# A change to a kernel

A Trainium2 kernel in Tile. Each change is traced through the code before it is run; then its result is given, and at the end why.

## The inputs

From the reference program:

~~~python
D_MODEL = 1024
BATCH = 1
SEQ = 512
DEPTH = 2
GRID_W = 64
CTX_LEN = 256
A_GROUPS = 4
A_GROUP_DIM = 128
A_WIDTH = A_GROUPS * A_GROUP_DIM
B_WIDTH = 512
CONV_WIDTH = 31
CONV_PAD = (CONV_WIDTH - 1) // 2
AB_IN = A_WIDTH + 2 * B_WIDTH
AB_MIX = A_WIDTH + B_WIDTH
C_HEADS = 4
C_KV_HEADS = 2
C_GROUP = C_HEADS // C_KV_HEADS
C_HEAD_DIM = 128
C_WIDTH = C_HEADS * C_HEAD_DIM
C_KV_WIDTH = C_KV_HEADS * C_HEAD_DIM
D_HEADS = 4
D_NOPE = 128
D_ROPE = 64
D_V = 128
Q_LORA = 384
KV_LORA = 256
D_WIDTH = D_HEADS * D_V
CD_IN = C_WIDTH + 2 * C_KV_WIDTH + Q_LORA + KV_LORA + D_ROPE
CD_SPLITS = [C_WIDTH, C_WIDTH + C_KV_WIDTH, C_WIDTH + 2 * C_KV_WIDTH,
             C_WIDTH + 2 * C_KV_WIDTH + Q_LORA, C_WIDTH + 2 * C_KV_WIDTH + Q_LORA + KV_LORA]
CD_MIX = C_WIDTH + D_WIDTH
Q_BLOCK = 128
ROPE_THETA = 10000.0
N_GROUPS = 4
EXPERTS_PER_GROUP = 8
N_EXPERTS = N_GROUPS * EXPERTS_PER_GROUP
TOP_K = 2
EXPERT_FF = 512
EXPERT_BLOCK = 128
N_MOD = 6
RMS_EPS = 1e-6
~~~

The reference program's inputs, by name, type and shape:

~~~text
x: float32 [1, 512, 1024]
c: float32 [1, 1024]
ctx: float32 [1, 256, 1024]
c_ctx: float32 [1024]
mod_w: float32 [2, 1024, 6144]
mod_b: float32 [2, 6144]
norm_mix_g: float32 [2, 1024]
norm_ffn_g: float32 [2, 1024]
w_in_ab: float32 [1, 1024, 1536]
conv_w: float32 [1, 31, 512]
conv_b: float32 [1, 512]
conv_norm_g: float32 [1, 512]
w_out_ab: float32 [1, 1024, 1024]
w_in_cd: float32 [1, 1024, 1728]
q_norm_g: float32 [1, 128]
k_norm_g: float32 [1, 128]
cq_norm_g: float32 [1, 384]
ckv_norm_g: float32 [1, 256]
w_uq: float32 [1, 384, 768]
w_ukv: float32 [1, 256, 1024]
w_out_cd: float32 [1, 1024, 1024]
router_grp_w: float32 [2, 1024, 4]
router_grp_b: float32 [2, 4]
router_exp_w: float32 [2, 1024, 32]
router_exp_b: float32 [2, 32]
exp_w_gate: float32 [2, 32, 1024, 512]
exp_w_up: float32 [2, 32, 1024, 512]
exp_w_down: float32 [2, 32, 512, 1024]
final_norm_g: float32 [1024]
~~~

## The kernel

This version passes the check below. Parts that the changes do not touch are left out, as marked.

~~~python
import math
from contextlib import ExitStack
import concourse.bass as bass
import concourse.tile as tile
from concourse import mybir
F32 = mybir.dt.float32
F32R = mybir.dt.float32r
BF = mybir.dt.bfloat16
I32 = mybir.dt.int32
AF = mybir.ActivationFunctionType
ALU = mybir.AluOpType
AX = mybir.AxisListType
PSUM = bass.MemoryType.PSUM
P = 128
D = 1024
KD = D // P
NX = 512
NC_ = 256
NT = NX + NC_
EPS = 1e-6
FF = 512
NE = 32
SEG = ((0, NX), (NX, NC_))
# ... lines 24 to 27 left out
C_TOK = 57
C_G4 = 63
C_E8 = 67
C_ODD = 75
C_BLK = 83
C_TKL = 95
C_Q0 = 55
# ... lines 35 to 40 stand in the diff
    def __getattr__(self, name):
        f = getattr(self.eng, name)
        def run(*a, **k):
            i = f(*a, **k)
            self.tc.keep_in_program_order(i)
            return i
        return run
class Kern:
    def __init__(self, ctx, tc, A, out):
        self.ctx, self.tc, self.nc, self.A, self.out = ctx, tc, tc.nc, A, out
        self.n = 0
        self.dbg = None
        self.bg = []
        self.manual = False
        self.turn, self.whole, self.fixed = 7, True, False
    def nm(self, s):
        self.n += 1
        return f"{s}_{self.n}"
    def ps(self, hold=False):
        self.turn += not hold
        if self.whole and not hold and self.turn % 8 == 0:
            return self.bank()
        return self.psum.tile([P, 512], F32, name=self.nm("ps"), tag="ps")
    def bank(self):
        return self.psg.tile([P, 512], F32, name=self.nm("psg"), tag="psg")
    def split(self, pool, src, shape, tag, eng="v", lo_tag=None, dep=None):
        nc = self.nc
        hi = pool.tile(list(shape), F32R, name=self.nm("hi"), tag=tag)
        lo = pool.tile(list(shape), F32R, name=self.nm("lo"), tag=lo_tag or tag)
        i = nc.scalar.activation(hi, src, AF.Copy)
        if dep is not None:
            self.after(i, dep.ins.name)
        if eng == "v":
            nc.vector.tensor_tensor(lo, src, hi, op=ALU.subtract)
# ... lines 75 to 83 left out
    def mm3(self, outs, lhs, rhss, start, stop):
        T = Pinned(self.tc, self.nc.tensor) if self.fixed else self.nc.tensor
        lh, ll = lhs
        n = len(outs)
        for o, (rh, rl) in zip(outs, rhss):
            T.matmul(o, lh, rh, start=start, stop=False)
        for o, (rh, rl) in zip(outs, rhss):
            T.matmul(o, lh, rl, start=False, stop=False)
        for o, (rh, rl) in zip(outs, rhss):
            T.matmul(o, ll, rh, start=False, stop=stop)
    def setup(self):
        nc, tc, A = self.nc, self.tc, self.A
        E = self.ctx.enter_context
        self.const = E(tc.tile_pool(name="const", bufs=1))
        self.psum = E(tc.tile_pool(name="psum", bufs=7, space=PSUM))
        self.psg = E(tc.tile_pool(name="psg", bufs=1, space=PSUM))
        c = self.const
        self.cc = c.tile([P, KD, 2], F32, name="cc")
        nc.sync.dma_start(out=self.cc, in_=A["cc"])
        self.XT = []
        for k in range(KD):
            t = c.tile([P, NT], F32, name=f"xt{k}")
            self.XT.append(t)
        for k in range(KD):
            nc.sync.dma_start(out=self.XT[k], in_=A["xT"][k])
        self.cols = c.tile([P, NCOL], F32, name="cols")
        nc.sync.dma_start(out=self.cols, in_=A["cols"])
# ... lines 111 to 121 left out
        self.cst = c.tile([P, NCST], F32, name="cst")
        self.ident = self.cst[:, K_ID:K_ID + P]
# ... lines 124 to 126 left out
        dp = self.ctx.enter_context(tc.tile_pool(name="dram", bufs=1, space=bass.MemoryType.DRAM))
        self.h2d = [dp.tile([NT + 1, D], F32, name="h2d0"), dp.tile([NX + 1, D], F32, name="h2d1")]
        self.yd = [dp.tile([2 * NT, D], F32, name="yd0"), dp.tile([2 * NX, D], F32, name="yd1")]
# ... lines 130 to 133 left out
        for _ in self.mod_vec_g(*a):
# ... lines 135 to 138 left out
        held, po = [], None
# ... lines 140 to 154 left out
    def mod_mm(self, po, w, k, nt, pin=False):
# ... lines 156 to 163 left out
    def mod_fin(self, po, l, v, t0, nt, dep=None):
# ... lines 165 to 175 left out
        po = self.ps(True)
# ... lines 177 to 193 left out
    def rstd_g(self, pool, tag, src, segs, dim, more=0):
# ... lines 195 to 211 left out
        for _ in range(more):
# ... lines 213 to 229 left out
        for _ in range(n):
# ... lines 231 to 236 left out
    def norm_split(self, pool, tag, r, a, sh, segs, ks=range(KD), hp=None, htag=None):
        nc = self.nc
        n = segs[-1][0] + segs[-1][1]
        H, todo = [], []
        for k in [*ks, None]:
            if k is not None:
                t = pool.tile([P, n], F32, name=self.nm("nt"), tag=tag)
                hi = (hp or pool).tile([P, n], F32R, name=self.nm("hh"), tag=htag or tag)
# ... lines 245 to 252 left out
            if k is not None:
                todo = [(lo, t, slice(o, o + w), sh[:, k, v:v + 1], hi) for v, (o, w) in enumerate(segs)]
        return H
    def add_gated(self, m, ps, o, w, g, v):
        x = self.XT[m][:, o:o + w]
        self.nc.vector.scalar_tensor_tensor(x, ps[:, :w], g[:, m, v:v + 1], x, op0=ALU.mult, op1=ALU.add)
    def out_proj(self, *a):
        for _ in self.out_proj_g(*a):
# ... lines 261 to 278 left out
    def phase_a(self):
        nc, tc, A = self.nc, self.tc, self.A
        rt = ExitStack()
        rtp = rt.enter_context(tc.tile_pool(name="rtA", bufs=8, side="right"))
        stg = rt.enter_context(tc.tile_pool(name="stgA", bufs=4, side="right"))
        wsp = rt.enter_context(tc.tile_pool(name="wspA", bufs=6, side="right"))
        with ExitStack() as es:
            E = es.enter_context
# ... lines 287 to 293 left out
            H = []
# ... lines 295 to 382 left out
            pa = []
# ... lines 384 to 386 left out
                    x = act.tile([P, NT], F32, name=self.nm("pa"), tag="a3")
# ... lines 388 to 392 left out
            CX, CC = [], []
            for t in range(4):
                CX.append(rtp.tile([P, 516], F32, name=self.nm("tx"), tag="rt"))
                nc.sync.dma_start(out=CX[t], in_=A["dftx"][t])
            for t in range(2):
                CC.append(act.tile([P, 512], F32, name=self.nm("tc"), tag="a3"))
                nc.sync.dma_start(out=CC[t], in_=A["dftt"][t])
            Y, U = [], []
# ... lines 401 to 414 left out
            mid = [self.ps(True) for _ in range(2)]
            for po, ts, n, tab in ((mid[0], range(4), 258, CX), (mid[1], range(4, 6), 256, CC)):
                fourier([(po[32 * g:32 * g + 1], 0, g, slice(64, 65)) for g in range(4)], ts, n, tab)
            half = slice(0, 64), slice(64, P)
# ... lines 419 to 444 left out
            og = self.out_proj_g(stg, wsp, "w_out", range(4), Y, SEG, self.mod[0, 2], 0)
# ... lines 446 to 458 left out
            src = cv
# ... lines 460 to 494 left out
    def phase_c(self, pss):
        self.turn = 2
        nc, tc, A = self.nc, self.tc, self.A
        V, S, T = nc.vector, nc.scalar, nc.tensor
        rt = ExitStack()
        rtp = rt.enter_context(tc.tile_pool(name="rtC", bufs=8, side="right"))
        stg = rt.enter_context(tc.tile_pool(name="stgC", bufs=3, side="right"))
        wsp = rt.enter_context(tc.tile_pool(name="wspC", bufs=6, side="right"))
        with ExitStack() as es:
            E = es.enter_context
            pool = lambda n, b: E(tc.tile_pool(name=n, bufs=b, reuse_waits="tile"))
# ... lines 506 to 511 left out
                raw = stg.tile([P, n], F32, name=self.nm("wc"), tag="stg")
# ... lines 513 to 516 left out
            ahead = {i: wload("w_cd", i * D, (KD, P), self.squared) for i in order[:1]}
# ... lines 518 to 528 left out
            H = self.norm_split(a3, "a3", r, a1, self.mod[1, 0], SEG)
# ... lines 530 to 604 left out
            def trans_unit(u):
# ... lines 606 to 611 left out
                for b in range(2):
                    po = self.ps()
                    for j in range(3):
                        kt = 3 * b + j
# ... lines 616 to 620 left out
            def value_unit(u):
                hv, out, qh = u["half"], u["out"], u["qt"] // 2
                if qh == 0:
                    op, ot = u["pool"]
# ... lines 625 to 634 left out
            def units(q, k, vs, vc, scale, out, pool, **rope):
                us, half = [], None
                for qt in range(4):
                    if qt % 2 == 0:
                        half = {}
# ... lines 640 to 715 left out
            def mla_qr(hp):
# ... lines 717 to 720 left out
                for i in range(2):
                    own, other = slice(64 * i, 64 * i + 64), slice(64 - 64 * i, 128 - 64 * i)
# ... lines 723 to 781 left out
    def moe(self, l, segs, outp, rt, last=False):
        self.turn = 7 - l
        nc, tc, A = self.nc, self.tc, self.A
        V, S, T, G = nc.vector, nc.scalar, nc.tensor, nc.gpsimd
        n = segs[-1][0] + segs[-1][1]
        nt = n // P
        nv = len(segs)
        sh2, gate = self.mod[l, 3], self.mod[l, 5]
        h2d, yd = self.h2d[l], self.yd[l]
        vt = lambda t_: 0 if t_ < NX // P else 1
        with ExitStack() as es:
            E = es.enter_context
            ring = E(tc.tile_pool(name=f"ring{l}", bufs=7, reuse_waits="tile"))
            wp = E(tc.tile_pool(name=f"moep{l}", bufs=1, reuse_waits="tile"))
            shared = [None]
            def slot(w=4096, dt=F32):
                return ring.tile([P, w], dt, name=self.nm("ring"), tag="ring")
            def keep(shape, dt=F32, tag=None, bufs=1, q=0):
                nm = self.nm("mk")
                if tag is None:
                    return wp.tile([P] + list(shape), dt, name=nm, tag=nm)
                if shared[0] is not None:
                    if (tag, q) not in shared[0]:
                        shared[0][tag, q] = wk.tile([P] + list(shape), dt, name=nm, tag=tag, bufs=bufs)
                    return shared[0][tag, q]
                return wk.tile([P] + list(shape), dt, name=nm, tag=tag, bufs=bufs)
# ... lines 808 to 817 left out
            hs = slot()
            off = [0]
            sm = lambda *shape: carve(hs, off, *shape)
            a2 = self.mod_scale(l, 4, C_FFNG)
            zb = keep([256], BF)
            V.memset(zb, 0.0)
# ... lines 824 to 832 stand in the diff
            idb = self.ident[:, None, :].to_broadcast([P, KD, P])
            cb = sm(nv, 36)
            sm0 = off[0]
            ssum, sqb, qv = sm(n), sm(n), sm(nv, 36)
            rwa, rws = [], []
            for v in range(nv):
                rwa.append(sm(KD, 36))
            sm1 = off[0]
            for v in range(nv):
                rws.append(sm(KD, 36))
                V.tensor_tensor(rwa[v], rw, bck(a2[:, :, v], 36), op=ALU.mult)
                V.tensor_tensor(rws[v], rw, bck(sh2[:, :, v], 36), op=ALU.mult)
            da, dsh = [None] * nv, [None] * nv
            def diag(X, dst, col):
                X.tensor_tensor(dst, idb, bck(col, P), op=ALU.mult)
            def logit_shift():
                pcb = self.ps()
                for v in range(nv):
                    q = qv[:, v, :]
                    V.tensor_reduce(q, rws[v].rearrange("p k e -> p e k"), axis=AX.X, op=ALU.add)
                    V.tensor_tensor(q, q, rb, op=ALU.add)
                    T.matmul(pcb[:, 36 * v:36 * v + 36], self.ones, q, start=True, stop=True)
                V.tensor_copy(cb.rearrange("p v c -> p (v c)"), pcb[:, :36 * nv])
                off[0] = sm1
# ... lines 857 to 873 stand in the diff
                    next(lg_, None)
            pG = self.ps(True)
            T.matmul(pG[:, :37 * nt], zb[:, 0:P], zb[:, :37 * nt], start=True, stop=False)
            G3 = pG[:, :37 * nt].rearrange("p (t c) -> p t c", c=37)
            def stats(k):
                for t_ in range(nt):
                    T.matmul(G3[:, t_, 0:36], self.XT[k][:, P * t_:P * t_ + P], rwa[vt(t_)][:, k, :], start=False, stop=False)
                if k == 0:
                    S.activation(ssum, self.XT[k][:, :n], AF.Square)
# ... lines 883 to 887 left out
            for _ in outp():
                if m:
                    stats(m - 1)
                m += 1
                if m == 3:
                    load(6 if nv == 2 else 5)
                    logit_shift()
# ... lines 895 to 907 stand in the diff
                G.memset(xs, 0.0)
                G.memset(xg, 0.0)
            stats(KD - 1)
            if nv == 2:
                load(1)
            self.exp_set()
            shr = [keep([D], tag="xt", bufs=2) for _ in range(nv if nv == 2 else 0)]
            def shift_rows(v, hh):
                po = self.ps()
                T.matmul(po, self.ones, dsh[v][:, 4 * hh:4 * hh + 4, :].rearrange("p k c -> p (k c)"), start=True, stop=True)
# ... lines 918 to 924 stand in the diff
                    for q in range(4):
                        k = 4 * hh + q
                        if nv == 1:
                            T.transpose(po[:, P * q:P * q + P], self.XT[k][:, P * t_:P * t_ + P], self.ident)
                        else:
                            T.matmul(po[:, P * q:P * q + P], self.XT[k][:, P * t_:P * t_ + P], da[vt(t_)][:, k, :], start=True, stop=True)
                    pos_.append(po)
                tms[t_] = (tm, pos_, [])
            def evac(t_, hh, X):
                tm, pos_, done = tms[t_]
                cs_ = slice(512 * hh, 512 * hh + 512)
# ... lines 936 to 1002 left out
            og = sm(nt, 4)
# ... lines 1004 to 1025 left out
            RH = keep([2, nt, 192], BF)
# ... lines 1027 to 1076 left out
            for q in range(2):
                x = keep([nt, P], BF, tag="Sx", bufs=2)
                for t_ in range(nt):
                    V.tensor_scalar(x[:, t_, :], iota, pos[:, nt * q + t_:nt * q + t_ + 1], None, op0=ALU.is_equal)
                oh.append(x)
            V.tensor_tensor(rs, rk, ck, op=ALU.subtract)
            def placed(c):
                po = self.ps()
                for q in range(2):
                    for t_ in range(nt):
                        T.matmul(po[:, :c.stop - c.start], oh[q][:, t_, :], RH[:, q, t_, c], start=t_ == 0 and q == 0, stop=t_ == nt - 1 and q == 1)
                return po
# ... lines 1089 to 1102 stand in the diff
                eng[0] = nc.sync
            G.memset(RH[:, 0, :, 160:192], 0.0)
            G.tensor_scalar(RH[:, 1, :, 160:192], O[:, 1], float(n), None, op0=ALU.mult)
            ge = sm(nt, 4)
            V.tensor_tensor(ge, Gl, bc(gm, 4), op=ALU.subtract)
            S.activation(ge, ge, AF.Exp)
            ex = sm(nt)
            V.tensor_tensor(ex, m2, m1, op=ALU.subtract)
            S.activation(ex, ex, AF.Exp)
            gs = sm(nt)
# ... lines 1113 to 1126 left out
            pb = placed(slice(64, 192))
            tb = keep([32])
            V.tensor_reduce(tb, third(pb[:, 0:96]), axis=AX.X, op=ALU.add)
            def out_rows(dst, ids, choice):
                x = sm(ids.shape[-1])
                V.tensor_scalar(x, ids, 0.0, 8192.0, op0=ALU.is_lt, op1=ALU.mult)
                V.tensor_tensor(x, x, ids, op=ALU.add)
                V.tensor_tensor(dst, x, choice, op=ALU.add)
# ... lines 1135 to 1140 stand in the diff
                    pw = self.ps()
                    T.matmul(pw[:, :32], self.cst[:, K_PRM + P * q:K_PRM + P * q + P], tb, start=True, stop=True)
                    V.tensor_copy(wd[:, q], pw[:, :32])
            cnt = keep([32])
            V.tensor_copy(cnt, pc[:, :32])
            nbf = keep([4, 32])
            ov = keep([32])
            V.tensor_tensor(ov, cnt, capf, op=ALU.subtract)
            bm = keep([32, 12], tag="S")
            V.tensor_tensor(bm, ov[:, :, None].to_broadcast([P, 32, 12]), ccol(C_BLK, 12, 32), op=ALU.is_gt)
            V.tensor_reduce(nbf[:, 0], bm, axis=AX.X, op=ALU.add)
            V.tensor_tensor(nbf[:, 1], cnt, capf, op=ALU.min)
            V.tensor_scalar(nbf[:, 1], nbf[:, 1], 64.0, None, op0=ALU.is_gt)
            two = lambda q: nbf[:, q].rearrange("p (a b) -> p a b", b=2)
# ... lines 1155 to 1161 stand in the diff
            V, S, T, G = nc.vector, nc.scalar, Pinned(tc, nc.tensor), nc.gpsimd
            self.whole = False
            rsk = rs.rearrange("p (k t) -> p k t", k=2)
            def spill_ids(cur, c):
                pq = self.ps()
                for q in range(2):
                    d = rsk[:, q]
                    if cur is not None:
                        d = keep([nt], tag="rd")
                        V.tensor_scalar(d, rsk[:, q], cur, None, op0=ALU.subtract)
                    x = keep([nt, P], BF, tag="Sx", bufs=2)
                    V.tensor_tensor(x, self.cst[:, K_I64:K_I64 + P][:, None, :].to_broadcast([P, nt, P]), bc(d, P), op=ALU.is_equal)
                    for t_ in range(nt):
                        r_ = RH[:, q, t_, :][:, c]
                        T.matmul(pq[:, :r_.shape[-1]], x[:, t_, :], r_, start=q == 0 and t_ == 0, stop=q == 1 and t_ == nt - 1)
                return pq
            def spill_cols(f, i, pq, w):
                V.tensor_reduce(f[:, 0], pq[:, 0:2 * w].rearrange("p (h e) -> p e h", h=2), axis=AX.X, op=ALU.add)
                V.tensor_copy(i[:, 0], f[:, 0])
                V.tensor_scalar(f[:, 0], f[:, 0], -1.0, None, op0=ALU.add)
                V.tensor_reduce(f[:, 1], third(pq[:, 2 * w:5 * w]), axis=AX.X, op=ALU.add)
                V.tensor_scalar(f[:, 2], f[:, 0], 0.0, 8192.0, op0=ALU.is_lt, op1=ALU.mult)
                V.tensor_tensor(f[:, 2], f[:, 2], f[:, 0], op=ALU.add)
                V.tensor_tensor(i[:, 1], f[:, 2], pq[:, 5 * w:6 * w], op=ALU.add)
# ... lines 1186 to 1195 stand in the diff
                xt = keep([KD, np_], tag=tag, bufs=bufs)
                for hh in range(2):
                    po = self.ps()
                    for q in range(4):
                        k = 4 * hh + q
                        T.transpose(po[:, np_ * q:np_ * q + np_], src[rows, P * k:P * k + P], self.ident[rows, rows])
                    dst = xt[:, 4 * hh:4 * hh + 4, :]
                    sv = po[:, :4 * np_].rearrange("p (q c) -> p q c", q=4)
                    if nv == 1:
                        for q in range(4):
                            k = 4 * hh + q
                            if hh:
                                V.tensor_scalar(xt[:, k, :], po[:, np_ * q:np_ * q + np_], a2[:, k, 0:1], sh2[:, k, 0:1], op0=ALU.mult, op1=ALU.add)
                            else:
                                S.activation(xt[:, k, :], po[:, np_ * q:np_ * q + np_], AF.Identity, bias=sh2[:, k, 0:1], scale=a2[:, k, 0:1])
                    elif hh:
                        V.tensor_copy(dst, sv)
# ... lines 1213 to 1248 stand in the diff
                    d, p = dst[64 * i:64 * i + 64, 512 * dh:512 * dh + 512], pd[64 * dh:64 * dh + 64, :]
                    if add:
                        V.tensor_tensor(d, p, d, op=ALU.add)
                    else:
                        S.activation(d, p, AF.Copy)
            def combine(ms, yh, yl, sel):
                for m in ms:
                    pss = [self.ps() for _ in segs]
                    for z, y in enumerate((yh, yl)):
                        for p, (o, w) in zip(pss, segs):
                            T.matmul(p[:, :w], y(m), sel(m)[:, o:o + w], start=z == 0, stop=z == 1)
                    for v, (p, (o, w)) in enumerate(zip(pss, segs)):
                        self.add_gated(m, p, o, w, gate, v)
            def spill_gather(e, ids):
                G.indirect_dma_start(
                    out=xs[half(e % 2)], out_offset=None, in_=h2d,
                    in_offset=bass.IndirectOffsetOnAxis(ap=ids[0:64], axis=0),
                    bounds_check=n, oob_is_err=False)
            def spill_sel(so, h, idc):
                V.tensor_scalar(so[h], self.cst[h, K_IOTA:K_IOTA + n], idc[h], None, op0=ALU.is_equal)
# ... lines 1269 to 1275 stand in the diff
                    S.activation(ys[half(e % 2), cs_], p, AF.Copy)
                scatter(ys[half(e % 2)], rows[0:64])
            def spill_split(e, parts, yh, yl):
                for cs_, p in parts:
                    S.activation(yh[half(e % 2), cs_], p, AF.Copy)
                for cs_, p in parts:
                    V.tensor_tensor(yl[half(e % 2), cs_], p, yh[half(e % 2), cs_], op=ALU.subtract)
            def clear(i, *ts):
                for t in ts:
                    G.memset(t[half(i)].bitcast(F32), 0.0)
            def spill_combine(h, so, yh, yl):
                combine(range(KD), lambda m: yh[h, P * m:P * m + P], lambda m: yl[h, P * m:P * m + P], lambda m: so[h, :])
            def scatter(y, rows):
                G.indirect_dma_start(
                    out=yd, out_offset=bass.IndirectOffsetOnAxis(ap=rows, axis=0), in_=y, in_offset=None,
                    bounds_check=2 * n - 1, oob_is_err=False)
            def spill_rest(e, W, blocks, ys, direct):
# ... lines 1293 to 1295 left out
                with tc.For_i(0, blocks, 1):
                    V.tensor_scalar(cur, cur, 64.0, None, op0=ALU.add)
                    pq = spill_ids(cur, slice(e, 192, 32))
                    io, ii = keep([3, 1], tag="rio"), keep([2, 1], I32, tag="rii")
                    spill_cols(io, ii, pq, 1)
                    spill_gather(e, ii[:, 0])
                    if not direct:
                        spill_sel(so, half(e % 2), io[:, 0])
                    parts = spill_block(W, e, io[:, 1])
                    if direct:
                        spill_store(e, parts, ys[0], ii[:, 1])
# ... lines 1307 to 1318 stand in the diff
                for p, (o, w) in zip(pss, segs):
                    T.matmul(p[:, :w], self.ones, self.eps.to_broadcast([P, w]), start=True, stop=False)
# ... lines 1321 to 1335 stand in the diff
                V.tensor_tensor(sqs[7], sqs[7], sqs[6], op=ALU.add)
                total(1)
                total(3)
                total(5)
                total(7, True)
                if not last:
                    po = self.ps(True)
                    for k in range(KD):
                        self.mod_mm(po, early[k], k, KD, pin=True)
                    self.held = po
                return pss
            def finish(r):
# ... lines 1348 to 1351 left out
                rb = self.rstd_fin(ring, "ring", r, segs, D)
                for m in range(KD):
                    o = res[m]
                    if m in (3, 6):
                        G.tensor_tensor(o, o, rb, op=ALU.mult)
                    else:
                        V.scalar_tensor_tensor(o, self.XT[m][:, :n], self.cols[:, C_FING + m:C_FING + m + 1], rb, op0=ALU.mult, op1=ALU.mult)
                    nc.sync.dma_start(out=self.out[m], in_=o)
            half = lambda i: slice(64 * i, 64 * i + 64)
# ... lines 1361 to 1377 stand in the diff
                        for i in range(2):
                            e = 2 * pr_ + i
                            spill_gather(e, si[:, 0, e:e + 1])
                            if not direct:
                                clear(i, *ys)
                                spill_sel(so, half(i), sf[:, 0, e:e + 1])
                        for i in range(2):
                            e = 2 * pr_ + i
                            with tc.If(rs_[i] > 0):
                                parts = spill_block(Ws[i], e, sf[:, 1, e:e + 1])
                                if direct:
                                    spill_store(e, parts, ys[0], si[:, 1, e:e + 1])
                                else:
                                    spill_split(e, parts, *ys)
                        if not direct:
                            spill_combine(slice(0, P), so, *ys)
                        for i in range(2):
# ... lines 1395 to 1466 stand in the diff
                finish(r)
            self.whole = True
            return r
def layout(i):
    import numpy as np
    f = lambda a: np.ascontiguousarray(np.asarray(a))
    kp = lambda w: np.asarray(w).reshape(KD, P, -1)
    A = {}
# ... lines 1475 to 1482 left out
    cols = np.zeros((P, NCOL), np.float32)
# ... lines 1484 to 1497 left out
    cst = np.zeros((P, NCST), np.float32)
# ... lines 1499 to 1512 left out
    W = np.asarray(i["w_in_cd"])[0]
# ... lines 1514 to 1547 left out
    gu = np.concatenate([g, u], 6)
    turn = np.arange(NE).reshape(4, 4, 2).transpose(1, 0, 2).reshape(NE)
# ... lines 1550 to 1584 left out
    A = {n: nc.dram_tensor(n, a.shape, mybir.dt.from_np(a.dtype), kind="ExternalInput").ap() for n, a in arrays.items()}
# ... lines 1586 to 1591 left out
~~~

## The check

Each version is built for the chip and then run in the instruction-level simulator with its race detector on. The run must end, and the outputs must be finite and agree with the reference within bounds. A version can fail by a data race, a semaphore race, a deadlock, NaN or inf, wrong values, a read of memory that it has not written, or a refusal by the build. The simulator fills memory that was never written with NaN and refuses most reads of bytes that still belong to an earlier tile. Tile gives a tile its slot at its first write; tiles of one tag take their slots in the order in which the code first writes them, while other ready work may be reordered; a deadlock over slots is found when the kernel is built.

## Change 1, to the kernel above

~~~diff
--- before.py
+++ after.py
@@ -35,6 +35,7 @@
 NCOL = 101
 K_ID, K_IOTA, K_TRI, K_PRM, K_I64 = 0, 128, 896, 1024, 1280
 NCST = 1408
+ORDER = (0, 2, 1, 3, 4, 6, 5, 8, 7, 9, 12, 13, 10, 11, 14, 15)
 class Pinned:
     def __init__(self, tc, eng):
         self.tc, self.eng = tc, eng
@@ -824,9 +825,6 @@
             iota = keep([P], BF)
             V.tensor_copy(iota, self.cst[:, K_IOTA:K_IOTA + P])
             nc.sync.dma_start(out=h2d[0:1, :].rearrange("o (p c) -> (o p) c", c=P), in_=zb[0:8].bitcast(F32))
-            for a in range(2 * nt):
-                nc.sync.dma_start(out=yd[P * a:P * a + P, :].rearrange("p (b c) -> p b c", c=P),
-                                  in_=zb.bitcast(F32)[:, None, :].to_broadcast([P, KD, P]))
             rw, rb = sm(KD, 36), sm(36)
             nc.sync.dma_start(out=hs[:, 0:36 * (KD + 1)], in_=A["rw"][l])
             bck = lambda ap, w: ap[:, :, None].to_broadcast([P, KD, w])
@@ -857,17 +855,21 @@
                 if nv == 2:
                     da[0] = sm(KD, P)
                     diag(G, da[0], a2[:, :, 0])
-            lq, spare = [], []
+            lq, spare, taken = [], [], []
             eng = [nc.sync]
             pin = tc.keep_in_program_order
             def load_parts():
-                for e in range(0, NE, 2):
-                    for src in (A["gu"][l, e, 0], A["gu"][l, e, 1], A["gu"][l, e + 1, 0], A["gu"][l, e + 1, 1], A["dn"][l, e], A["dn"][l, e + 1]):
-                        a = slot() if len(lq) % 8 != 6 else spare[0].tile([P, 4096], F32, name=self.nm("ring"), tag="ring")
-                        for c in ((slice(0, 2048), slice(2048, 4096)) if len(lq) >= 3 * NE - 3 else (slice(0, 4096),)):
-                            pin(eng[0].dma_start(out=a[:, c], in_=src[:, c]))
-                        lq.append(a)
-                        yield
+                gu = lambda p, i, h: A["gu"][l, 2 * ORDER[p] + i, h]
+                dn = lambda p, i: A["dn"][l, 2 * ORDER[p] + i]
+                todo = [gu(0, 0, 0)]
+                for p in range(16):
+                    todo += [gu(p, 0, 1), gu(p, 1, 0), dn(p, 0), gu(p, 1, 1), dn(p, 1)] + ([gu(p + 1, 0, 0)] if p < 15 else [])
+                for src in todo:
+                    a = slot() if len(lq) % 8 != 6 or taken else spare[0].tile([P, 4096], F32, name=self.nm("ring"), tag="ring")
+                    for c in ((slice(0, 2048), slice(2048, 4096)) if len(lq) >= 3 * NE - 3 else (slice(0, 4096),)):
+                        pin(eng[0].dma_start(out=a[:, c], in_=src[:, c]))
+                    lq.append(a)
+                    yield
             lg_ = load_parts()
             def load(k):
                 for _ in range(k):
@@ -895,13 +897,13 @@
             rt.close()
             spare.append(E(tc.tile_pool(name=f"ringx{l}", bufs=1, reuse_waits="tile")))
             wk = E(tc.tile_pool(name=f"moew{l}", bufs=1, reuse_waits="tile"))
-            xg = wk.tile([P, D], F32, name="xg", tag="xg")
+            xg = wk.tile([P, D], F32, name="xg")
             xs = wk.tile([P, D], F32, name="xs")
-            hb = wk.tile([P, D], F32, name="hb")
+            hb = wk.tile([P, 2, 2, P], F32, name="hb")
             k3 = lambda t: t.rearrange("p (k c) -> p k c", k=KD)
             V, S, T, G = (Pinned(tc, e) for e in (nc.vector, nc.scalar, nc.tensor, nc.gpsimd))
             if nv == 2:
-                da[1], dsh[0], dsh[1] = (k3(t) for t in (xg, xs, hb))
+                da[1], dsh[0], dsh[1] = (k3(t) for t in (xg, xs, keep([D], tag="y3", bufs=3)))
                 for t, c in ((dsh[0], sh2[:, :, 0]), (dsh[1], sh2[:, :, 1]), (da[1], a2[:, :, 1])):
                     diag(G, t, c)
             else:
@@ -918,7 +920,7 @@
                 return lambda: S.activation(shr[v][:, 512 * hh:512 * hh + 512], po, AF.Copy)
             tms = {}
             def token_major(t_):
-                tm = hb if t_ % 3 == 2 else keep([D], tag="y3", bufs=2)
+                tm = keep([D], tag="y3", bufs=3)
                 pos_ = []
                 for hh in range(2):
                     po = self.ps()
@@ -1089,14 +1091,16 @@
             pb = placed(slice(0, 64))
             idf, idi = keep([16]), keep([16], I32)
             V.tensor_reduce(idf, pb[:, 0:64].rearrange("p (h a b) -> p a h b", h=2, b=2), axis=AX.XY, op=ALU.add)
-            V.tensor_copy(idi, idf)
+            pad = sm(16)
+            V.tensor_scalar(pad, idf, 0.5, 8192.0, op0=ALU.is_lt, op1=ALU.mult)
+            V.tensor_tensor(idi, pad, idf, op=ALU.add)
             V.tensor_scalar(idf, idf, -1.0, None, op0=ALU.add)
             def gather(pr_):
                 return G.indirect_dma_start(
                     out=xg, out_offset=None, in_=h2d,
                     in_offset=bass.IndirectOffsetOnAxis(ap=idi[:, pr_:pr_ + 1], axis=0),
                     bounds_check=n, oob_is_err=False)
-            gather(0)
+            gather(ORDER[0])
             if nv == 1:
                 eng[0] = G
                 load(2)
@@ -1135,6 +1139,13 @@
             chc, yrow = keep([16]), keep([16], I32)
             V.tensor_reduce(chc, pb[:, 96:128].rearrange("p (a b) -> p a b", b=2), axis=AX.X, op=ALU.add)
             out_rows(yrow, idf, chc)
+            back, bf = keep([2, nt], I32), [sm(nt), sm(nt)]
+            V.tensor_tensor(bf[0], og[:, :, 0], og[:, :, 1], op=ALU.add)
+            V.tensor_scalar(bf[0], bf[0], -8192.0, 8191.0, op0=ALU.mult, op1=ALU.add)
+            V.tensor_tensor(bf[1], self.cols[:, C_TOK:C_TOK + nt], self.cols[:, C_TKL:C_TKL + nt], op=ALU.add)
+            V.tensor_tensor(bf[0], bf[0], bf[1], op=ALU.add)
+            V.tensor_copy(back[:, 0], bf[0])
+            V.tensor_scalar(back[:, 1], bf[0], float(n), None, op0=ALU.add)
             wd = keep([2, 32])
             def slot_weights():
                 for q in range(2):
@@ -1155,7 +1166,8 @@
             V.tensor_reduce(nbf[:, 3, 0:16], two(0), axis=AX.X, op=ALU.add)
             V.tensor_reduce(nbf[:, 2, 0:16], two(1), axis=AX.X, op=ALU.add)
             V.tensor_tensor(nbf[:, 2, 0:16], nbf[:, 2, 0:16], nbf[:, 3, 0:16], op=ALU.add)
-            V.tensor_copy(nbf[:, 2:4, 16:32], nbf[:, 2:4, 0:16])
+            for p, r_ in enumerate(ORDER):
+                G.tensor_copy(nbf[0:1, 2:4, 16 + p:17 + p], nbf[0:1, 2:4, r_:r_ + 1])
             nbi = keep([4, 32], I32)
             V.tensor_copy(nbi, nbf)
             G.memset(hs[:, 0:1], 0.0)
@@ -1186,10 +1198,9 @@
             sf, si = keep([3, 32]), keep([2, 32], I32)
             def spill_table():
                 spill_cols(sf, si, spill_ids(None, slice(0, 192)), 32)
-            def weights(e):
-                b, i = 6 * (e // 2), e % 2
-                return ([g.rearrange("p (k c f) -> p k c f", k=4, c=2) for g in lq[b + 2 * i:b + 2 * i + 2]],
-                        lq[b + 4 + i].rearrange("p (k d) -> p k d", k=4))
+            def weights(p):
+                return [(lambda h, i=i: lq[6 * p + 2 * i + h * (1 + i)].rearrange("p (k c f) -> p k c f", k=4, c=2),
+                         lambda i=i: lq[6 * p + 3 + 2 * i].rearrange("p (k d) -> p k d", k=4)) for i in range(2)]
             spills = []
             def xpose(src, rows, tag, bufs):
                 np_ = rows.stop - rows.start
@@ -1213,36 +1224,32 @@
                     else:
                         S.activation(dst, sv, AF.Copy)
                 return xt
-            def gate_up(W, xt, s, wcol, mid=None, bank=None, tag=""):
-                po = (bank or self.ps)()
-                for k in range(KD):
-                    if mid and k == KD // 2:
-                        mid()
+            def gate_up(po, W, xt, s, ks):
+                for k in ks:
                     for c in range(2):
-                        T.matmul(po[64 * c:64 * c + 64, :], xt[:, k, s], W[0][k // 4][:, k % 4, c, :], start=k == 0, stop=k == KD - 1)
-                sg = keep([256], tag="sg")
-                S.activation(sg, po[:, :256], AF.Silu)
-                h = [hb[:, P * b:P * b + P] for b in ((6, 7) if tag else (0, 1))]
+                        T.matmul(po[64 * c:64 * c + 64, :], xt[:, k, s], W[0](k // 4)[:, k % 4, c, :], start=k == 0, stop=k == KD - 1)
+            def gated(po, wcol):
+                h = hb[:, 0]
+                S.activation(h.rearrange("p b c -> p (b c)"), po[:, :256], AF.Silu)
                 for b in range(2):
-                    cs_ = slice(P * b, P * b + P)
-                    V.scalar_tensor_tensor(h[b], sg[:, cs_], wcol, po[:, 256 + P * b:384 + P * b], op0=ALU.mult, op1=ALU.mult)
+                    V.scalar_tensor_tensor(h[:, b], h[:, b], wcol, po[:, 256 + P * b:384 + P * b], op0=ALU.mult, op1=ALU.mult)
                 return h
-            def turned(h, tag=""):
-                ht = []
+            def turned(h):
                 for b in range(2):
                     po = self.ps()
-                    T.transpose(po[:, :P], h[b], self.ident)
-                    ht.append(keep([P], tag=f"ot{b}") if tag == "o" else hb[:, P * (2 + 2 * int(tag) + b):P * (3 + 2 * int(tag) + b)])
-                    S.activation(ht[b], po[:, :P], AF.Copy)
-                return ht
-            def down(W, ht, mid=None):
+                    T.transpose(po[:, :P], h[:, b], self.ident)
+                    S.activation(hb[:, 1, b], po[:, :P], AF.Copy)
+                return [hb[:, 1, b] for b in range(2)]
+            def extra(W, xt, s, wcol):
+                po = self.ps()
+                gate_up(po, W, xt, s, range(KD))
+                return down(W, turned(gated(po, wcol)))
+            def down(W, ht):
                 pd = self.ps()
                 for j, kt in enumerate((0, 2, 1, 3)):
-                    if mid and j == 2:
-                        mid()
                     for dh in range(2):
                         T.matmul(pd[64 * dh:64 * dh + 64, :], ht[kt % 2][:, 64 * (kt // 2):64 * (kt // 2) + 64],
-                                 W[1][:, kt, 512 * dh:512 * dh + 512], start=j == 0, stop=j == 3)
+                                 W[1]()[:, kt, 512 * dh:512 * dh + 512], start=j == 0, stop=j == 3)
                 return pd
             def place(dst, i, pd, add=True):
                 for dh in range(2):
@@ -1269,7 +1276,7 @@
             def spill_block(W, e, wc):
                 i = e % 2
                 xt = xpose(xs, half(i), "xto", 1)
-                pd = down(W, turned(gate_up(W, xt, slice(0, 64), wc, tag="o"), "o"))
+                pd = extra(W, xt, slice(0, 64), wc)
                 return [(slice(512 * dh, 512 * dh + 512), pd[64 * dh:64 * dh + 64, :]) for dh in range(2)]
             def spill_store(e, parts, ys, rows):
                 for cs_, p in parts:
@@ -1307,12 +1314,6 @@
                     else:
                         spill_split(e, parts, *ys)
                         spill_combine(half(e % 2), so, *ys)
-            def fetched(m):
-                pss_ = [self.ps() for _ in segs]
-                for t_ in range(nt):
-                    o = P * t_ - segs[vt(t_)][0]
-                    T.matmul(pss_[vt(t_)][:, o:o + P], fy[t_][:, P * m:P * m + P], self.ident, start=o == 0, stop=False)
-                return pss_
             def token_rstd():
                 sqs = [t[:, n * q:n * q + n] for t in (slot(), slot()) for q in range(4)]
                 pss = [self.bank()] + [self.ps(True) for _ in segs[1:]]
@@ -1321,15 +1322,8 @@
                 def total(k, stop=False):
                     for p, (o, w) in zip(pss, segs):
                         T.matmul(p[:, :w], self.ones, sqs[k][:, o:o + w], start=False, stop=stop)
-                yh, yl, sel = pend
-                ahead = fetched(0)
                 for m in range(KD):
-                    pss_, ahead = ahead, fetched(m + 1) if m + 1 < KD else None
-                    for z, y in enumerate((yh, yl)):
-                        for p, (o, w) in zip(pss_, segs):
-                            T.matmul(p[:, :w], y(m), sel(m)[:, o:o + w], start=False, stop=z == 1)
-                    for v, (p, (o, w)) in enumerate(zip(pss_, segs)):
-                        self.add_gated(m, p, o, w, gate, v)
+                    combine([m], *pend)
                     self.squared = S.activation(sqs[m], self.XT[m][:, :n], AF.Square)
                     if m in (1, 3, 5):
                         G.tensor_tensor(sqs[m], sqs[m], sqs[m - 1], op=ALU.add)
@@ -1361,17 +1355,16 @@
             def value(q, e, hi):
                 kw = dict(min_val=0, max_val=hi) if hi else {}
                 return nc.values_load(nbi[0:1, q, e:e + 1], **kw)
-            def overflow(pr_, Ws, xt, y, ys, direct):
+            def overflow(pos_, pr_, Ws, xt, y, ys, direct):
                 shared[0] = {}
-                if pr_ % 8 == 0:
-                    spills[:] = nc.values_load_multi_w_load_instructions(nbi[0:1, 2, pr_:pr_ + 8])[1]
-                with tc.If(spills[pr_ % 8] > 0, label=f"ov{l}_{pr_}"):
+                if pos_ % 8 == 0:
+                    spills[:] = nc.values_load_multi_w_load_instructions(nbi[0:1, 2, 16 + pos_:24 + pos_])[1]
+                with tc.If(spills[pos_ % 8] > 0, label=f"ov{l}_{pr_}"):
                     tc.mark_branch_hint_location(f"sp{l}_{pr_}", "LikelyTaken", [mybir.EngineType.PE])
                     for i in range(2):
                         e = 2 * pr_ + i
                         with tc.If(value(1, e, None) > 0):
-                            h = gate_up(Ws[i], xt, half(1 - i), wd[:, 1 - i, e:e + 1], tag="o")
-                            place(y, 1 - i, down(Ws[i], turned(h, "o")), False)
+                            place(y, 1 - i, extra(Ws[i], xt, half(1 - i), wd[:, 1 - i, e:e + 1]), i == 1)
                     with tc.If(value(3, pr_, None) > 0, label=f"sp{l}_{pr_}"):
                         rs_ = [value(0, 2 * pr_ + i, 12) for i in range(2)]
                         so = None if direct else keep([n], F32R, tag="S")
@@ -1395,72 +1388,105 @@
                             with tc.If(rs_[i] > 1):
                                 spill_rest(2 * pr_ + i, Ws[i], rs_[i] - 1, ys, direct)
                 shared[0] = None
-            xts = {0: xpose(xg, slice(0, P), "xt", 2)}
-            gather(1)
+            def read_back(t_):
+                v = stage[0][:, 2048 * (t_ % 2):2048 * (t_ % 2) + 2048].rearrange("p (q c) -> p q c", q=2)
+                for q in range(2):
+                    G.memset(v[:, q], 0.0)
+                    G.indirect_dma_start(
+                        out=v[:, q], out_offset=None, in_=yd,
+                        in_offset=bass.IndirectOffsetOnAxis(ap=back[:, q, t_:t_ + 1], axis=0),
+                        bounds_check=2 * n - 1, oob_is_err=False)
+            def merge(t_):
+                v = stage[0][:, 2048 * (t_ % 2):2048 * (t_ % 2) + 2048].rearrange("p (q c) -> p q c", q=2)
+                V.tensor_tensor(v[:, 0], v[:, 0], v[:, 1], op=ALU.add)
+                for hh in range(2):
+                    po = self.ps()
+                    for q in range(4):
+                        T.transpose(po[:, P * q:P * q + P], v[:, 0, P * (4 * hh + q):P * (4 * hh + q) + P], self.ident)
+                    for q in range(4):
+                        k = 4 * hh + q
+                        x = self.XT[k][:, P * t_:P * t_ + P]
+                        V.scalar_tensor_tensor(x, po[:, P * q:P * q + P], gate[:, k, vt(t_):vt(t_) + 1], x, op0=ALU.mult, op1=ALU.add)
+                if t_ + 2 < nt:
+                    read_back(t_ + 2)
+            mc = lambda m: slice(P * m, P * m + P)
+            xt = xpose(xg, slice(0, P), "xt", 2)
+            gather(ORDER[1])
             load(1)
-            fy = []
-            def fetch_rows(j):
-                a = slot()
-                v = a.rearrange("p (t q c) -> p t q c", t=2, q=2)
-                for t_ in range(2):
+            pend, stage = None, []
+            other = self.ps(True)
+            pa = self.bank()
+            gate_up(pa, weights(0)[0], xt, half(0), range(4))
+            slot_weights()
+            for p, r_ in enumerate(ORDER):
+                direct = r_ % 4 < 2
+                y = keep([D], tag="y3", bufs=3)
+                ys = [xs] if direct else [keep([D], F32R, tag="y3", bufs=3) for _ in range(2)]
+                G.memset(y[64:128], 0.0)
+                W = weights(p)
+                tc.mark_branch_hint_location(f"ov{l}_{r_}", "LikelyTaken", [mybir.EngineType.PE])
+                if p == 12:
+                    stage.append(spare[0].tile([P, 4096], F32, name=self.nm("ring"), tag="ring"))
+                    for t_ in range(2):
+                        read_back(t_)
+                gate_up(pa, W[0], xt, half(0), range(4, KD))
+                h = gated(pa, wd[:, 0, 2 * r_:2 * r_ + 1])
+                if p > 12 and 2 * (p - 13) < nt:
+                    merge(2 * (p - 13))
+                gate_up(other, W[1], xt, half(1), range(2))
+                ht = turned(h)
+                if p == 0:
+                    spill_table()
+                if pend:
+                    combine(range(4), *pend)
+                gate_up(other, W[1], xt, half(1), range(2, 4))
+                if pend:
+                    combine(range(4, KD), *pend)
+                place(y, 0, down(W[0], ht), False)
+                overflow(p, r_, W, xt, y, ys, direct)
+                load(4)
+                if p == 15 and not last:
+                    early = []
                     for q in range(2):
-                        o = n * q + P * (2 * j + t_)
-                        pin(nc.sync.dma_start(out=v[:, t_, q], in_=yd[o:o + P, :]))
-                    V.tensor_tensor(v[:, t_, 0], v[:, t_, 0], v[:, t_, 1], op=ALU.add)
-                    fy.append(v[:, t_, 0])
-            for pr_ in range(16):
-                direct = pr_ < 15
-                y = keep([D], tag="y3", bufs=2)
-                ys = [xs] if direct else [keep([D], F32R, tag="y3", bufs=2), keep([D], F32R, tag="xg")]
-                G.memset(y, 0.0)
-                if pr_:
+                        a = slot()
+                        for j in range(2):
+                            pin(nc.sync.dma_start(out=a[:, 2048 * j:2048 * j + 2048].rearrange("p (k n) -> p k n", k=2), in_=A["modw"][1, 2, 2 * q + j]))
+                        early += [a[:, D * k:D * k + D] for k in range(4)]
+                gate_up(other, W[1], xt, half(1), range(4, 6))
+                own = xt
+                if p < 15:
+                    xt = xpose(xg, slice(0, P), "xt", 2)
+                    if p < 14:
+                        gather(ORDER[p + 2])
+                gate_up(other, W[1], own, half(1), range(6, KD))
+                if p == 11:
+                    taken.append(1)
+                else:
                     load(1)
-                W = [weights(2 * pr_ + i) for i in range(2)]
-                wcol = lambda i: wd[:, i, 2 * pr_ + i:2 * pr_ + i + 1]
-                ht = [None] * 2
-                def turn(i, h, also=None):
-                    def run():
-                        ht[i] = turned(h, str(i))
-                        if also:
-                            also()
-                    return run
-                h = gate_up(W[0], xts[pr_], half(0), wcol(0), None if pr_ else slot_weights, self.bank)
-                tc.mark_branch_hint_location(f"ov{l}_{pr_}", "LikelyTaken", [mybir.EngineType.PE])
-                h = gate_up(W[1], xts[pr_], half(1), wcol(1), turn(0, h, None if pr_ else spill_table))
-                if not direct:
-                    for j in range(2):
-                        fetch_rows(j)
-                overflow(pr_, W, xts[pr_], y, ys, direct)
-                load(4)
-                if not direct:
-                    if nt > 4:
-                        fetch_rows(2)
-                    if not last:
-                        early = []
-                        for q in range(2):
-                            a = slot()
-                            for j in range(2):
-                                pin(nc.sync.dma_start(out=a[:, 2048 * j:2048 * j + 2048].rearrange("p (k n) -> p k n", k=2), in_=A["modw"][1, 2, 2 * q + j]))
-                            early += [a[:, D * k:D * k + D] for k in range(4)]
-                pd = down(W[0], ht[0], turn(1, h))
+                h = gated(other, wd[:, 1, 2 * r_ + 1:2 * r_ + 2])
+                if p > 12 and 2 * (p - 13) + 1 < nt:
+                    merge(2 * (p - 13) + 1)
+                if p < 15:
+                    pa = self.bank()
+                    nw = weights(p + 1)[0]
+                    gate_up(pa, nw, xt, half(0), range(2))
+                ht = turned(h)
+                if p < 15:
+                    gate_up(pa, nw, xt, half(0), range(2, 4))
+                place(y, 1, down(W[1], ht))
                 load(1)
-                if pr_ + 1 < 16:
-                    xts[pr_ + 1] = xpose(xg, slice(0, P), "xt", 2)
-                    if pr_ + 2 < 16:
-                        gather(pr_ + 2)
-                place(y, 0, pd)
-                place(y, 1, down(W[1], ht[1]))
                 if direct:
-                    scatter(y, yrow[:, pr_:pr_ + 1])
-            yh, yl = ys
-            for q in range(2):
-                cs_ = slice(512 * q, 512 * q + 512)
-                S.activation(yh[:, cs_], y[:, cs_], AF.Copy)
-                V.tensor_tensor(yl[:, cs_], y[:, cs_], yh[:, cs_], op=ALU.subtract)
-            sel = keep([n], F32R, tag="S")
-            V.tensor_scalar(sel, self.cst[:, K_IOTA:K_IOTA + n], idf[:, 15:16], None, op0=ALU.is_equal)
-            mc = lambda m: slice(P * m, P * m + P)
-            pend = (lambda m: yh[:, mc(m)], lambda m: yl[:, mc(m)], lambda m: sel)
+                    scatter(y, yrow[:, r_:r_ + 1])
+                    pend = None
+                    continue
+                yh, yl = ys
+                for q in range(2):
+                    cs_ = slice(512 * q, 512 * q + 512)
+                    S.activation(yh[:, cs_], y[:, cs_], AF.Copy)
+                    V.tensor_tensor(yl[:, cs_], y[:, cs_], yh[:, cs_], op=ALU.subtract)
+                sel = keep([n], F32R, tag="S")
+                V.tensor_scalar(sel, self.cst[:, K_IOTA:K_IOTA + n], idf[:, r_:r_ + 1], None, op0=ALU.is_equal)
+                pend = ((lambda m, a=yh: a[:, mc(m)]), (lambda m, a=yl: a[:, mc(m)]), (lambda m, a=sel: a))
             self.exp_set()
             r = token_rstd()
             if last:
~~~

### Trace

1. The hunks, in the diff's order.
 - `ORDER`: a new permutation of the 16 expert pairs.
 - The `yd` zeroing loop of `2 * nt` DMAs is removed.
 - `load_parts`: new weight order, `taken`, and the `len(lq) % 8 != 6 or taken` choice of slot.
 - `xg` loses its tag, `hb` becomes [P,2,2,128], `dsh[1]` and `tm` move to tag `y3` with bufs=3.
 - `idi` gets `pad`; the first gather uses `ORDER[0]`.
 - `back`, `bf`: row indices for reading `yd`.
 - `nbf[:, 2:4, 16:32]`: one full copy becomes sixteen GpSimd copies on partition 0.
 - `weights`, `gate_up`, `gated`, `turned`, `extra`, `down`: split up, with `hb` as buffer.
 - `token_rstd` uses `combine([m], *pend)`; `fetched` is gone.
 - `overflow` takes a position; `read_back` and `merge` are new; the main loop is rewritten with PSUM tiles `pa` and `other`.

2. Do the weight indices match the new load order? `todo` for pair p gives 6p: gu(0,0), 6p+1: gu(0,1), 6p+2: gu(1,0), 6p+3: dn(0), 6p+4: gu(1,1), 6p+5: dn(1). `lq[6 * p + 2 * i + h * (1 + i)]` gives 0, 1 for i=0 and 2, 4 for i=1. `lq[6 * p + 3 + 2 * i]` gives 3 and 5. p=15 ends at 95, and 96 tiles are listed. The indices agree.

3. Can `stage` collide with a weight in the single `spare` slot? Spare indices are 6, 14, ..., 70, then 78. Taking 6+1+1 = 8 loads before the loop for `nv == 2` and 6 per trip, p=11 begins at 74; `load(4)` makes 78; `taken.append(1)` replaces one load; the final `load(1)` creates index 78, now through `slot()`. Index 70 = 6·11+4 is used in p=11, and `stage` is first written in p=12. For `nv == 1` the loads are 5+2+1 = 8 too. No collision.

4. Does `yd` without zeroing give unwritten rows? `turn` reorders the 32 experts so that pair r belongs to group r % 4, and `direct = r_ % 4 < 2` means groups 0 and 1. Direct pairs 0,1,4,5,8,9,12,13 stand at positions 0,2,4,6,7,9,10,11, all before p=12, where `read_back` starts. `bf[0]` is `og0+og1` times -8192 plus 8191, so -1 for groups 0 and 1 and 8191 otherwise, plus the sum of the TOK and TKL columns. The column contents are left out; the -1 fits `idf`, which also carries the token plus one. Other groups exceed `2 * n - 1` and keep the zeros of `G.memset(v[:, q], 0.0)`. Both choices of a token lie in its group. The scatter and gather share the GpSimd queue, but the Trainium skill's DMA page says one queue does not order two DMAs; `yd` is a pool tile, so its accesses carry tracked waits. This closes.

5. Does `pad` leave garbage in `xg`? An empty slot gets index 8192 > n, so the row keeps the previous contents. `xg` is either memset or was filled by `diag(G, da[1], ...)`, hence finite; an empty slot's weight is a sum of one-hot products, zero, and its output row is out of bounds or matches no iota. Finite times zero is zero.

6. Is `y` fully written when only `G.memset(y[64:128], 0.0)` remains? `place(y, 0, ..., False)` writes rows 0..63 before `overflow`. In it, i=0 overwrites rows 64..127 and i=1 adds to rows 0..63. The last `place(y, 1, ...)` adds to zero or to the overflow result. Every half has a writer first.

7. Can `y3` with bufs=3 deadlock? Trip p=1 (r=2) holds y, yh, yl. In p=2, y takes the slot freed by the split; `combine(range(4), ...)` and `combine(range(4, KD), ...)` then read yh, yl. At p=3, y and two `ys` are needed, when those reads have been issued. In p=13, after the nondirect p=12, `ys` is first written in `overflow` or at the end, both after `combine`. At the start, `dsh[1]` holds one `y3` tile until `shift_rows` has used it. No circle is seen.

8. `hb[:, 1, b]` is consumed by `down(W[0], ht)` before `extra` in `overflow` rewrites it; `h` of expert 1 is made after. `other` is one held PSUM bank, its accumulation opened at k=0 and closed at k=7; nothing else has that bank in between, and `pa` is a separate bank. In-order matmuls and tracked reads close it.

9. Now `nbf = keep([4, 32])`: with no tag it is a fresh tile of `wp`, 128 partitions × 4 × 32. Who writes it? Rows 0 and 1, full width: the reduce and the min/is_gt lines, all partitions. Rows 3 and 2, columns 0..15: the two reduces and the add, all partitions. Columns 16..31 of rows 2 and 3 were written on all partitions by `V.tensor_copy(nbf[:, 2:4, 16:32], nbf[:, 2:4, 0:16])`, which is removed. Its replacement, `G.tensor_copy(nbf[0:1, 2:4, 16 + p:17 + p], nbf[0:1, 2:4, r_:r_ + 1])`, writes sixteen columns on partition 0 only. Partitions 1..127, 2 × 16 columns, have no writer.

10. Does anyone read them? The next lines are `nbi = keep([4, 32], I32)` and `V.tensor_copy(nbi, nbf)`, unsliced: all 128 partitions, 128 elements each, so 127 × 32 elements without a writer. Is there a memset between? The seven old lines of this hunk are contiguous and the lines from `nbf = keep([4, 32])` to it are printed; none fills the tile. Later loads read only `nbi[0:1, ...]`, so the numbers would not reach an output, yet the read itself happens, unconditionally. The bytes are either never written or left from a pool of an earlier phase.

11. Weighing: the buffers, indices and orders of the new loop close as far as printed. The read of `nbf` beyond partition 0 happens on every schedule, in the first `moe` call, before the expert loop. The forecast is a refused read of unwritten or foreign bytes at `V.tensor_copy(nbi, nbf)`; the remaining doubt is whether a conversion whose result nobody uses is let through.

Verdict before the run: it reads memory that it has not written, or goes out of bounds (chance of passing: 17 in 100).

### Result

The version deadlocked.

~~~text
DeadlockException: Deadlock detected!
Tile ring_482_3460 (needed by I-3461, InstDMACopy from kernel.py::870) is waiting for a slot of tag 'ring' of pool 'ring0' (bufs=7); all of that tag's slots are held by ring_335_2319, ring_336_2321, ring_337_2323, ring_338_2325, ring_339_2327, ring_340_2329, ring_418_2904.
Tile ps_430_3016 (needed by I-3006, BassTileConditionalBlock from kernel.py::1362) is waiting for a slot of tag 'ps' of pool 'psum' (bufs=7); only 1 of that tag's slots is held (by ps_419_2906), but this control-flow block can't start until as many are free as its body uses.
If the tiles on a line above must be live at the same time, raise bufs= for their tag or give some of them another tag.
  line 1613, in kernel: with tile.TileContext(nc) as tc, ExitStack() as ctx:
~~~

## Trying a fix

The second line of the message is the root. Before the loop, `other = self.ps(True)` takes `ps_419_2906`; `gate_up(other, ...)` writes it before `overflow` and again after. The conditional block of line 1362, likely `overflow` at `p == 0`, draws on all seven slots of 'ps' and finds six free. The ring line follows: `ring_482_3460` is the first load after that block, while the weights it needs are still held. The repair is to keep `other` off 'ps'. The bank of 'psg' is free from `gated(pa, ...)` until the next `pa = self.bank()`, exactly the life of `other` in one trip, and the body takes none. The same patch mends the fault of steps 9 and 10: the `nbf` copies are widened to all partitions.

~~~diff
--- before.py
+++ after.py
@@ -1168,5 +1168,5 @@
             V.tensor_tensor(nbf[:, 2, 0:16], nbf[:, 2, 0:16], nbf[:, 3, 0:16], op=ALU.add)
             for p, r_ in enumerate(ORDER):
-                G.tensor_copy(nbf[0:1, 2:4, 16 + p:17 + p], nbf[0:1, 2:4, r_:r_ + 1])
+                G.tensor_copy(nbf[:, 2:4, 16 + p:17 + p], nbf[:, 2:4, r_:r_ + 1])
             nbi = keep([4, 32], I32)
             V.tensor_copy(nbi, nbf)
@@ -1415,5 +1415,4 @@
             load(1)
             pend, stage = None, []
-            other = self.ps(True)
             pa = self.bank()
             gate_up(pa, weights(0)[0], xt, half(0), range(4))
@@ -1434,4 +1433,5 @@
                 if p > 12 and 2 * (p - 13) < nt:
                     merge(2 * (p - 13))
+                other = self.bank()
                 gate_up(other, W[1], xt, half(1), range(2))
                 ht = turned(h)
~~~

With `other` in 'psg', no 'ps' tile lives across the conditional block, so seven slots can be free. `pa` and `other` alternate in one bank, each read by `gated` before the next is written, so no circle arises and no space is added. After `overflow`, lq 0 to 3 free slots for `load(4)`. The wider copies fill `nbf`. What weighs against it is a fault the deadlock hid, perhaps in `yd` or the left-out column contents. Chance of passing: 77 in 100.

The patched version passed the check.

The run confirms that the build now orders everything and the check passes; the patched version was not run on a chip. The patch cures the slot fault and keeps the split expert loop. It gives up a bank of its own for `other`, whose first matmul now waits for `gated(pa, ...)`. In the try, "while the weights it needs are still held" is inexact: `ring_482_3460` needs a slot, and the weights of pair 0 (lq 0 to 5) with lq 7 hold all seven. No run tested the widened `nbf` copies alone, so "the fault of steps 9 and 10" is not proven.

## Why change 1 failed

The deciding rule is the message's own, for this control-flow block and tag `ps`: it can't start until as many slots are free as its body uses, here all seven. With `self.whole = False` every `self.ps()` in the body takes tag `ps`, and two `extra` calls alone make eight such tiles. Before the change both `gate_up` results were evacuated before `overflow`, so neither held a slot at the branch.

On a chip. The build stops while the instructions are being ordered, so no program exists and nothing reaches a chip.

The trace in hindsight. Step 8 went wrong at its end: "In-order matmuls and tracked reads close it." That nothing else has the bank of `other` in between is true, but the step never counted the slots left for the `tc.If` in `overflow`. Printed code showed it: `psum` has bufs=7, `other` spans the call, and the body makes at least eight `ps` tiles.

Step 7 looked for a circle only in `y3`; step 3 counted load indices against the one `spare` slot that `stage` takes, but no ring slots against the branch.

Steps 9 to 11 named another risk: `nbf[0:1, ...]` leaves columns 16 to 31 of rows 2 and 3 unwritten on 127 partitions, and `V.tensor_copy(nbi, nbf)` reads them. The patched version copies all partitions and does not have it. The build stopped first, so whether that read alone would be refused was not run. Step 11 said that the buffers of the new loop close, which `other` refutes, and ranked the `nbf` read first although slot deadlocks are found at build time.

Step 4 closed the removed `yd` zeroing; the patched version passes without that loop, which bears it out for the check.

To carry over. When a change keeps a pool tile that the block's body does not use live across a `tc.If`, subtract it from that tag's bufs and compare the rest with the slots the block's body uses, before looking at run-time faults.
